# A change to a kernel

A Trainium2 kernel in raw Bass. Each change is traced through the code before it is run; then its result is given, and at the end why.

## The inputs

From the reference program:

~~~python
D_MODEL = 1024
BATCH = 1
SEQ = 512
DEPTH = 1
DEC_BATCH = 8
DEC_SEQ = 8
PAST_LEN = 4096
PAGE_SIZE = 128
N_META = 16
MLA_HEADS = 8
MLA_NOPE = 64
MLA_ROPE = 32
MLA_V = 64
MLA_KV_LORA = 256
MLA_Q_LORA = 768
MLA_SCALE = (MLA_NOPE + MLA_ROPE) ** -0.5
DSA_HEADS = 8
DSA_HEAD_DIM = 64
DSA_SCALE = DSA_HEAD_DIM ** -0.5
IDX_HEADS = 8
IDX_DIM = 64
TOPK_MAX = 256
D_FF = 2816
CONV_W = 3
ROPE_THETA = 10000.0
EPS = 1e-6
Q_BLOCK = 128
NEG_INF = -1e30
MIX_SIZES = (MLA_Q_LORA, MLA_KV_LORA, MLA_ROPE,
             DSA_HEADS * DSA_HEAD_DIM, DSA_HEADS * DSA_HEAD_DIM, DSA_HEADS * DSA_HEAD_DIM,
             IDX_HEADS * IDX_DIM, IDX_DIM, IDX_HEADS, D_MODEL, D_MODEL)
D_IN = (MLA_Q_LORA + MLA_KV_LORA + MLA_ROPE + 3 * DSA_HEADS * DSA_HEAD_DIM
        + IDX_HEADS * IDX_DIM + IDX_DIM + IDX_HEADS + 2 * D_MODEL)
kernel_name = 'mla_dsa_gated_hybrid_step'
~~~

The reference program's inputs, by name, type and shape:

~~~text
x_prompt: float32 [1, 512, 1024]
x_sample: float32 [8, 8, 1024]
cache_mla_ckv: float32 [1, 320, 128, 256]
cache_mla_kpe: float32 [1, 320, 128, 32]
cache_dsa_k: float32 [1, 320, 128, 8, 64]
cache_dsa_v: float32 [1, 320, 128, 8, 64]
cache_idx_k: float32 [1, 320, 128, 64]
state_ffn_conv: float32 [1, 8, 2, 2816]
page_table: int32 [8, 32]
meta_tokens: float32 [16, 1024]
norm1_g: float32 [1, 1024]
w_in: float32 [1, 1024, 5224]
g_q: float32 [1, 768]
g_kv: float32 [1, 256]
w_uq: float32 [1, 768, 8, 96]
w_uk: float32 [1, 256, 8, 64]
w_uv: float32 [1, 256, 8, 64]
w_br_a: float32 [1, 512, 1024]
w_br_b: float32 [1, 512, 1024]
w_o: float32 [1, 1024, 1024]
norm2_g: float32 [1, 1024]
w_ffn_g: float32 [1, 1024, 2816]
w_ffn_u: float32 [1, 1024, 2816]
ffn_conv_w: float32 [1, 3, 2816]
ffn_conv_b: float32 [1, 2816]
w_ffn_d: float32 [1, 2816, 1024]
final_g: float32 [1024]
~~~

## The kernel

This version passes the check below. Parts that the changes do not touch are left out, as marked.

~~~python
from contextlib import ExitStack
import numpy as np
import concourse.bass as bass
import concourse.mybir as mybir
F32 = mybir.dt.float32
I32 = mybir.dt.int32
U32 = mybir.dt.uint32
ACT = mybir.ActivationFunctionType
ALU = mybir.AluOpType
AX = mybir.AxisListType
D = 1024
KD = D // 128
NP = 528
# ... lines 14 to 16 left out
NS = NB * NT
H = 8
# ... lines 19 to 25 left out
NEG = -1e30
# ... lines 27 to 29 left out
DSA_SCALE = 64.0 ** -0.5
TOPK_P = 132
TOPK_S = 256
NTILE = 5
TW = [128, 128, 128, 128, 80]
NCOL = 592
LAST = 576
UP_A = 376
UP_B = NCOL - UP_A
C_CQ, C_CKV, C_KPE, C_QB, C_KB, C_VB, C_QI, C_KI, C_WI, C_GA, C_GB = (
# ... lines 40 to 61 left out
    def sem(self, signal):
        name = SHARED.get(signal, signal)
        if name not in self.sems:
            self.sems[name] = self.ctx.enter_context(self.nc.semaphore(name))
        return self.sems[name]
    def tick(self, signal, *key, by=1):
        name = SHARED.get(signal, signal)
        self.count[name] = self.count.get(name, 0) + by
        assert (signal, *key) not in self.now or not key, (signal, key)
        self.now[(signal, *key)] = self.count[name]
        self.last.sem, self.last.value = self.sem(signal), self.count[name]
        return by
    def upto(self, signal, *key):
        return 1 if self.values is None else self.values[(signal, *key)]
# ... lines 76 to 82 left out
        self.mem, self.at, self.end = mem, start, end
    def take(self, *shape, dtype=F32):
        n = int(np.prod(shape))
        assert self.at + n <= self.end, ("SBUF", shape, self.at + n - self.end)
        v = self.mem[:, self.at:self.at + n]
        self.at += n
        if dtype is not F32:
            v = v.bitcast(dtype)
        if len(shape) == 2:
            v = v.rearrange("p (a b) -> p a b", a=shape[0])
        elif len(shape) == 3:
            v = v.rearrange("p (a b c) -> p a b c", a=shape[0], b=shape[1])
        elif len(shape) == 4:
            v = v.rearrange("p (a b c d) -> p a b c d", a=shape[0], b=shape[1], c=shape[2])
        return v
def token_cols(m):
    return slice(128 * m, 128 * m + TW[m])
def trunk(nc, I, O, scratch, events):
    ctx = ExitStack()
    with ctx:
        S = Signals(nc, ctx, events)
        sem, tick, upto, same, last = S.sem, S.tick, S.upto, S.same, S.last
        mem = ctx.enter_context(nc.sbuf_tensor("mem", [128, 53200], F32))
        PS = ctx.enter_context(nc.psum_tensor("PS", [128, 8, 512], F32))
        K = Region(mem, 0, 31000)
        ident = K.take(128)
# ... lines 109 to 127 left out
        qbT, kbT, vb = K.take(4, NCOL), K.take(4, NCOL), K.take(5, 512)
        ql_s, qpe_s, qi_s = K.take(2, 512), K.take(512), K.take(512)
# ... lines 130 to 151 left out
        T = Region(mem, 53200 - TOPK_S - 64, 53200)
        slot_bias = T.take(TOPK_S)
        new_bias = T.take(8, 8)
        picks_at = A.at
        HALF = PAST // 2
        ROW = HALF + NT
        pick_scores = mem[:, picks_at:picks_at + ROW]
# ... lines 159 to 171 stand in the diff
        rows_at = P.at
        rows = P.take(5, 1024)
        q_wide = P.take(2, 512)
        prod_at = P.at
        prod = P.take(1024)
        v_sums = prod[:, 512:1024]
        dots_k = P.take(16, 64)
# ... lines 179 to 185 stand in the diff
        head_max, head_sum = P.take(8), P.take(8)
        C = Region(mem, K.at, rows_at)
        C2 = Region(mem, heads_at, qb_at)
        C3 = Region(mem, sel_at, picks_at)
        vb_at = qb_at + 2 * 4 * NCOL
# ... lines 191 to 220 left out
        o_mixT = mem[:, heads_at + 8192:heads_at + 8192 + KD * NCOL].rearrange("p (a b) -> p a b", a=KD)
        F1.take(8192 + KD * NCOL - 6 * 2048)
        h2T = mem[:, F1.at:F1.at + KD * NCOL].rearrange("p (a b) -> p a b", a=KD)
        F1.take(5, D)
        x2 = F1.take(5, D)
        hT_at = F2.at
        F2.take(KD, NCOL)
        up_at = F2.at
# ... lines 229 to 235 stand in the diff
        x_norm = mem[:, hT_at:hT_at + 2048].rearrange("p (a b) -> p a b", a=2)
        conv_out = mem[:, K.at:K.at + FF]
        conv_w = mem[:, K.at + FF:K.at + FF + 88]
        conv_rows = mem[:, K.at + FF + 96:K.at + FF + 96 + 128]
        last_two = mem[:, K.at + FF + 256:K.at + FF + 256 + 36].rearrange("p (a b) -> p a b", a=2)
# ... lines 241 to 254 left out
        banks, before = {}, {}
# ... lines 256 to 323 left out
        def load_w(sp, name):
# ... lines 325 to 334 left out
            else:
                at = {"c0": 0, "c1": 512, "g0": C_GA, "g1": C_GB, "g2": C_GA + 512, "g3": C_GB + 512}.get(name)
                at = chunk_at[name][0] if at is None else at
                sp.dma_start(dst, w[:, :, at:at + 512]).then_inc(sem(f"w_{name}_in"), tick(f"w_{name}_in", name, by=16))
# ... lines 339 to 349 left out
        def act_unit(act, u):
# ... lines 351 to 371 left out
            elif kind == "kl":
                act.copy(kT[0:64, :, 512:528], PS[0:64, b[0], 0:128].rearrange("p (h n) -> p h n", h=H)).then_inc(
                    sem("unit_act"), tick("unit_act", *u))
            elif kind == "ql":
                act.copy(ql_s[:, m, :].rearrange("p (b h t) -> p h b t", b=NB, h=H),
                                PS[:, b[0], :].rearrange("p (h b t) -> p h b t", h=H, b=NB)).then_inc(
# ... lines 378 to 384 left out
            elif kind == "gt":
# ... lines 386 to 388 left out
                act.activation(gate_out[:, m % 2, UP_A:NCOL], PS[:, b[1], 0:UP_B], ACT.Sigmoid).then_inc(
                    sem("unit_act"), tick("unit_act", *u))
        def act_turn(act, key):
# ... lines 392 to 394 left out
            cols = token_cols(m)
# ... lines 396 to 426 left out
        def rope(dve, link, dst, src, cos, sin, half):
# ... lines 428 to 430 left out
            wide = lambda t: t.unsqueeze(1).to_broadcast([n, h, t.shape[1]])
# ... lines 432 to 436 left out
        def dve_unit(dve, link, u):
# ... lines 438 to 467 left out
            elif kind == "cq":
# ... lines 469 to 473 left out
                dve.tensor_scalar(small[r, 32 + 2 * m:33 + 2 * m], small[r, 32 + 2 * m:33 + 2 * m], 1.0 / KVL,
                                         EPS, ALU.mult, ALU.add).then_inc(
# ... lines 476 to 486 left out
            elif kind == "uq":
# ... lines 488 to 497 left out
                if m == 4:
                    dve.wait_ge(sem("q_roped"), upto("q_roped", m, 1))
                    dve.wait_ge(sem("turned"), upto("turned", "qi", 4, 2))
                    dve.tensor_copy(dup[0:NS].rearrange("p h (a n) -> p h a n", a=4),
                                           q[0:NS, :, 64:96].unsqueeze(2).to_broadcast([NS, H, 4, 32])).then_inc(
# ... lines 503 to 516 left out
        def pe_unit(pe, u):
# ... lines 518 to 526 left out
            cols = token_cols(m) if kind not in ("kn", "kl", "ql", "wt", "gt") else None
# ... lines 528 to 568 left out
            elif kind == "vm":
                pe.wait_ge(sem("wuv_in"), upto("wuv_in", 0))
                cols = token_cols(m) if m < 4 else slice(LAST, LAST + 16)
                n = 128 if m < 4 else 16
                ins = groups(0, wuv, 2, ckvT, 512)
            elif kind == "gt":
                name = f"g{m // 4}"
                pe.wait_ge(sem(f"w_{name}_in"), upto(f"w_{name}_in", name))
                at = 128 * (m % 4)
# ... lines 578 to 619 left out
        def pe_sturn(pe, key, srcs, width, right=None):
# ... lines 621 to 623 left out
            bank = PS[:, sturn_bank(key), :].rearrange("p (a n) -> p a n", n=width)
# ... lines 625 to 642 left out
        def pe_index_turn(pe, n):
# ... lines 644 to 647 left out
            for i in range(2):
# ... lines 649 to 652 left out
                for q in range(4):
                    at = 128 * (4 * (2 * g + i) + q)
                    ins = pe.transpose(PS[:, 2 + i, 128 * q:128 * q + 128], ik_raw[b % 5][:, at:at + 128], ident)
                ins.then_inc(sem("ik_turned"), tick("ik_turned", n, i))
        def pe_index(pe):
            def dots(n):
# ... lines 659 to 666 left out
                first, second = ikT[:, 2 * (no % 2), :], ikT[:, 2 * (no % 2) + 1, :]
# ... lines 668 to 672 left out
            def weigh(n):
# ... lines 674 to 721 left out
        def dve_index(dve, link):
# ... lines 723 to 739 left out
            dve.tensor_tensor(wb.rearrange("p (b n) -> p b n", b=NB)[:, :, 0:NT],
                              same_t.unsqueeze(1).to_broadcast([128, NB, NT]),
                              PS[:, 4, 0:NB].unsqueeze(2).to_broadcast([128, NB, NT]), ALU.mult).then_inc(
# ... lines 743 to 746 left out
            dve.tensor_tensor(pick_scores[HI, HALF:ROW], PS[HI, 7, 0:NT], causal8[HI], ALU.add).then_inc(
# ... lines 748 to 787 left out
        def sp_heads(sp):
            sp.wait_ge(sem("turned_act"), upto("turned_act", "uq", 4, 1))
            sp.dma_start(scratch["qi"], mem[:, lent_end:qb_at]).then_inc(sem("heads_stored"), tick("heads_stored", by=16))
            sp.dma_start(scratch["qT"], flat(qT)[0:96]).then_inc(sem("heads_stored"), tick("heads_stored", by=16))
            sp.wait_ge(sem("unit_act"), upto("unit_act", "kl", 0))
            sp.dma_start(scratch["kT"], flat(kT)[0:96]).then_inc(sem("heads_stored"), tick("heads_stored", by=16))
            sp.wait_ge(sem("unit_act"), upto("unit_act", "vm", 4))
            sp.dma_start(scratch["vm"][:, 0:2048], flat(vm)[:, 0:2048]).then_inc(
                sem("heads_stored"), tick("heads_stored", by=16))
            sp.dma_start(scratch["vm"][0:16, 2048:2560], flat(vm)[0:16, 2048:2560]).then_inc(
                sem("heads_stored"), tick("heads_stored", by=16))
        def sp_gates(sp):
# ... lines 800 to 802 left out
            for i, (j, ft) in enumerate(gate_tiles):
                sp.wait_ge(sem("unit_act"), upto("unit_act", "gt", i))
                sp.dma_start(scratch["gates"][:, j, ft, :], gate_out[:, i % 2, :]).then_inc(
# ... lines 806 to 827 left out
        def pe_latent(pe):
            phase_a_done(pe)
            def turn(b, k):
# ... lines 831 to 927 left out
        def act_latent(act):
            phase_a_done(act)
            def exp(b):
                row = row_scores[b % 2]
                act.wait_ge(sem("neg_max"), upto("neg_max", b))
                act.activation(row, row, ACT.Exp, bias=col[:, b % 2, 0:1], accum_out=col[:, b % 2, 1:2]).then_inc(
# ... lines 934 to 939 left out
            def dots(b):
# ... lines 941 to 965 left out
                if b == NB - 1:
                    act.dma_start(vb[:, 0:4, :], O["new_v_p"][0, 0, 0:512].rearrange("(m p) h d -> p m (h d)", p=128)
                                  ).then_inc(sem("vb_back"), tick("vb_back", by=16))
                    act.dma_start(flat(qT)[0:96], scratch["qT"]).then_inc(sem("heads_back"), tick("heads_back", by=16))
                    act.dma_start(flat(vm)[:, 0:2048], scratch["vm"][:, 0:2048]).then_inc(
                        sem("heads_back"), tick("heads_back", by=16))
                    act.dma_start(flat(vm)[0:16, 2048:2560], scratch["vm"][0:16, 2048:2560]).then_inc(
                        sem("heads_back"), tick("heads_back", by=16))
            def outputs(b):
# ... lines 975 to 981 left out
                act.activation(st[:, 5:7], st[:, 0:4:2], ACT.Exp, bias=st[:, 4:5], scale=-1.0).then_inc(
# ... lines 983 to 1014 left out
        def find_rows(dve, link, i):
# ... lines 1016 to 1037 left out
            elif i == NPG + 1:
                dve.scalar_tensor_tensor(out=phys[q], in0=phys[q], scalar=float(PAGE), in1=off_f[q],
                                                op0=ALU.mult, op1=ALU.add).then_inc(
# ... lines 1041 to 1044 left out
            elif i < NPG + 2 + NT:
                j = i - NPG - 2
                link(dve.tensor_scalar(hit[q], off_f[q], float(j), None, ALU.is_equal))
                link(dve.tensor_reduce(new_hit[q, j:j + 1], hit[q], AX.X, ALU.max))
            else:
# ... lines 1050 to 1055 stand in the diff
            dve.tensor_tensor(fold, ident[:, 0:64], ident[:, 64:128], ALU.add).then_inc(
                sem("fold_ready"), tick("fold_ready"))
# ... lines 1058 to 1073 left out
            for b in range(NB):
                row, cm, cl = row_scores[b % 2], chunk_max[:, b % 2, :], col[:, b % 2, :]
                for c in range(5):
                    at = 5 * b + c + 1
# ... lines 1078 to 1083 left out
                    if c < 4:
                        dve.wait_ge(sem("scored"), upto("scored", b, c))
                        dve.tensor_reduce(cm[:, c:c + 1], row[:, 512 * c:512 * c + 512], AX.X, ALU.max).then_inc(
# ... lines 1087 to 1089 left out
                dve.scalar_tensor_tensor(out=row[0:64, HALF:ROW], in0=PS[0:64, 0, 0:NT],
                                                scalar=MLA_SCALE, in1=causal8[0:64], op0=ALU.mult, op1=ALU.add).then_inc(
                    sem("new_scored"), tick("new_scored", b))
                dve.wait_ge(last.sem, last.value)
                link(dve.tensor_reduce(cm[:, 4:5], row[:, HALF:ROW], AX.X, ALU.max))
                link(dve.tensor_reduce(cl[:, 11:12], cm, AX.X, ALU.max))
                dve.tensor_scalar(cl[:, 0:1], cl[:, 11:12], -1.0, None, ALU.mult).then_inc(
                    sem("neg_max"), tick("neg_max", b))
            top(NB - 1)
# ... lines 1099 to 1130 stand in the diff
        pturn_no = {t: i + 1 for i, t in enumerate(pturns)}
        def q_cols(m):
            return slice(128 * m, 128 * m + 128) if m < 4 else slice(LAST, LAST + 16)
        def scores_at(g):
            b = banks_p[g]
            return PS[:, b[0], :] if len(b) == 1 else PS[:, b[0]:b[0] + 2, :].rearrange("p a b -> p (a b)")
        def group_read(eng, g):
            eng.wait_ge(sem("relu_p_done" if g[0] == "i" else "masked"), upto("relu_p_done" if g[0] == "i" else "masked", g))
# ... lines 1139 to 1142 left out
        def pe_prompt(pe):
            phase_c_done(pe)
            def score(x):
                kind, m, i = x
                cols = [(slice(0, min(KEYS[m], 512)),) * 2]
# ... lines 1148 to 1157 left out
                for to, key_cols in cols:
                    for g in heads_of(x):
                        h = g[2]
                        par = slice(64 * (h % 2), 64 * (h % 2) + 64)
                        if kind == "i":
                            q, keys = qiT[par, h // 2, q_cols(m)], kiT[par]
                        elif kind == "b":
                            q, keys = qbT[par, h // 2, q_cols(m)], kbT[par, h // 2]
                        else:
                            q, keys = qT[0:96, h, q_cols(m)], kT[0:96, h]
# ... lines 1168 to 1170 left out
            def turn(t, srcs):
# ... lines 1172 to 1174 left out
                bank = PS[:, 4 + n % 2, :]
                at = 0
# ... lines 1177 to 1183 left out
            def turn_probs(g):
# ... lines 1185 to 1187 left out
                turn(("P", g), [probs[0:w, n % 4, a:a + k] for a, k in tiles_of(m)])
            def weigh(x):
# ... lines 1190 to 1192 left out
                pe.wait_ge(sem("pturn_out"), upto("pturn_out", ("P", heads_of(x)[1])))
                if n >= 4:
                    pe.wait_ge(sem("o_out"), upto("o_out", pairs_p[n - 4]))
# ... lines 1196 to 1216 left out
            def weigh_rows(x):
# ... lines 1218 to 1226 left out
                for f in range(2):
                    for p in range(4):
                        ins = pe.matmul(PS[32 * p:32 * p + H, 1, 128 * i:128 * i + 128], p_sel[:, f, q, :],
                                        v[:, f, 128 * p:128 * p + 128], start=f == 0, stop=f == 1)
# ... lines 1231 to 1239 stand in the diff
            act.wait_ge(sem("heads_stored"), upto("heads_stored"))
            act.dma_start(flat(kT)[0:96], scratch["kT"]).then_inc(sem("heads_back"), tick("heads_back", by=16))
            act.dma_start(mem[:, lent_end:qb_at], scratch["qi"]).then_inc(sem("qi_back"), tick("qi_back", by=16))
            phase_c_done(act)
            act.copy(oT_a[:, :, 512:512 + NS], oT_s)
# ... lines 1245 to 1255 left out
            def exp(g):
# ... lines 1257 to 1260 left out
                act.activation(probs[0:w, n % 4, 0:KEYS[m]], probs[0:w, n % 4, 0:KEYS[m]], ACT.Exp,
                                      bias=st[:, 0:1], scale=-1.0, accum_out=st[:, 2:3]).then_inc(
# ... lines 1263 to 1270 left out
            def out(g):
# ... lines 1272 to 1275 left out
                if n >= 4:
                    act.wait_ge(sem("o_done"), upto("o_done", pair_of(steps_p[n - 4])))
                bank = PS[:, 4 + pturn_no[t] % 2, :]
# ... lines 1279 to 1283 left out
            def output_out(x):
                kind, m, i = x
                w, n = QW[m], pair_no[x]
                act.wait_ge(sem("o_done"), upto("o_done", x))
                act.copy((oT_a if kind == "a" else oT_b)[:, i, q_cols(m)],
# ... lines 1289 to 1295 stand in the diff
                    for g in heads_of(x):
                        exp(g)
                    for q in [q for q in range(3, NS, 4) if v_step[q] == n]:
# ... lines 1299 to 1313 left out
        def dve_prompt(dve, link):
            phase_c_done(dve)
            def invert(g):
# ... lines 1317 to 1319 left out
                dve.reciprocal(st[:, 3:4], st[:, 2:3]).then_inc(sem("inverted_p"), tick("inverted_p", g))
# ... lines 1321 to 1326 left out
            added = 0
            def add_rows(g):
                dve.wait_ge(sem("v_turned"), upto("v_turned", g))
                dve.wait_ge(sem("o_new_out"), upto("o_new_out"))
                c = slice(4 * g, 4 * g + 4)
                for par in range(2):
                    r = slice(64 * par, 64 * par + 64)
                    ins = dve.tensor_tensor(oT_b[r, :, 512 + 4 * g:516 + 4 * g],
                                            PS[r, 3, :].rearrange("p (q n) -> p n q", q=4)[:, par:par + 103:34, :],
                                            prod[r, 0:512].rearrange("p (a b q) -> p b a q", a=4, b=2)[:, par, :, c],
                                            ALU.add)
                ins.then_inc(sem("o_b_out"), tick("o_b_out", g))
            dve.wait_ge(sem("mask_in"), upto("mask_in"))
            dve.memset(score_acc[:, 0:4], DUMMY)
            def sum_index(g):
                kind, m, h = g
                w, keys = QW[m], KEYS[m]
# ... lines 1344 to 1356 left out
                if h == H - 1:
# ... lines 1358 to 1360 left out
                    link(dve.tensor_tensor(acc[:, d:keys], acc[:, d:keys], wide_tri[0:w, 512:512 + keys - d],
                                           ALU.add))
            def mask_scores(g):
                kind, m, h = g
                w, keys, n = QW[m], KEYS[m], step_no[g]
                if kind == "a" or m == 0:
# ... lines 1367 to 1373 stand in the diff
                    dve.wait_ge(sem("pturned"), upto("pturned", ("P", steps_p[n - 4])))
                dve.tensor_tensor_reduce(probs[0:w, n % 4, 0:keys], scores_at(g)[0:w, 0:keys], mask, scale, -NEG,
                                                ALU.add, ALU.min, stat[0:w, n % 6, 0:1]).then_inc(
                    sem("masked"), tick("masked", g))
            def pick(g):
                kind, m, h = g
                w, keys = QW[m], KEYS[m]
                rounds = TOPK_P // 8 + 1
                all_s = score_acc[0:w, 0:4 + keys]
                for _ in range(rounds * h // H, rounds * (h + 1) // H):
# ... lines 1384 to 1396 stand in the diff
                for g in heads_of(x):
                    mask_scores(g)
                if picking:
                    pick(heads_of(x)[0])
# ... lines 1401 to 1408 stand in the diff
                    add_rows(added)
                    added += 1
            for g in range(added, NS // 4):
                add_rows(g)
            same(("o_b_ready",), ("o_b_out", NS // 4 - 1))
        def score_rows(dve, q):
# ... lines 1415 to 1418 left out
            dve.tensor_tensor(k, k, q_wide[:, q % 2, :].unsqueeze(1).to_broadcast([128, 2, 512]), ALU.mult).then_inc(
                sem("k_used"), tick("k_used", q))
            dve.wait_ge(last.sem, last.value)
            dve.tensor_reduce(dots_k[:, :, q], rows[:, q % 5, :].rearrange("p (a d) -> p a d", d=64), AX.X, ALU.add).then_inc(
                sem("k_scored"), tick("k_scored", q))
        def sp_prompt(sp):
            phase_c_done(sp)
            wait_stored(sp, "vb")
            sp.dma_start(vb_last[0:16], O["new_v_p"][0, 0, 512:528].rearrange("l h d -> l (h d)")).then_inc(
# ... lines 1428 to 1442 left out
                                      bass.IndirectOffsetOnAxis(ap=row_no[:, f, q:q + 1], axis=0)).then_inc(
                    sem(f"rows_in{q % 5}"), tick(f"rows_in{q % 5}", *((name, q) if f else ()), by=16))
# ... lines 1445 to 1467 stand in the diff
            for h in range(H):
                p = h // 2
                ins = pe.matmul(PS[:, 7, 64 * h:64 * h + 64], vb[0:NS, 4, 128 * p:128 * p + 128], p_new[0:NS, h, :],
                                start=True, stop=True)
            ins.then_inc(sem("o_new_done"), tick("o_new_done"))
# ... lines 1473 to 1479 stand in the diff
                                PS[:, f, :].rearrange("p (h q) -> p h q", h=H)).then_inc(
                    sem("sel_out"), tick("sel_out", f))
            act.wait_ge(sem("sel_turned"), upto("sel_turned", 2))
            act.copy(p_new[0:NS], PS[0:NS, 2, :].rearrange("p (h q) -> p h q", h=H)).then_inc(
                sem("sel_out"), tick("sel_out", 2))
            act.wait_ge(sem("o_new_done"), upto("o_new_done"))
# ... lines 1486 to 1515 stand in the diff
        up_pieces = [(kind, p) for p in range(NF // 2) for kind in ("g", "u")]
        down_pieces = [(n, p) for n in range(2) for p in range(6)]
        pieces = [("up", x) for x in up_pieces] + [("down", x) for x in down_pieces]
        piece_no = {x: i for i, x in enumerate(pieces)}
        def piece_slot(x):
            return w_slots[:, piece_no[x] % 6, :]
        def x_rows(m):
            if m == 0:
                return [(slice(0, NM), None), (slice(NM, 128), slice(0, 128 - NM))]
            if m < 4:
                return [(slice(0, 128), slice(128 * m - NM, 128 * m + 128 - NM))]
            return [(slice(NS, NS + 16), slice(512 - NM, 512))]
        def load_back(sp, u):
# ... lines 1529 to 1535 stand in the diff
                sem(f"gates_in{i % 4}"), tick(f"gates_in{i % 4}", u, by=16))
        def sp_merge(sp):
            br = [I[x][0].rearrange("(k p) n -> p k n", p=128) for x in ("w_br_a", "w_br_b")]
            for u in mix_units[0:4]:
                load_back(sp, u)
            sp.wait_ge(sem("o_done"), upto("o_done", ("a", 3, H // 2 - 1)))
            for n in range(2):
# ... lines 1543 to 1548 stand in the diff
                sp.dma_start(w_out[:, n], I["w_o"][0].rearrange("(k p) n -> p k n", p=128)
                                    [:, :, 512 * n:512 * n + 512]).then_inc(
                    sem("w_out_in"), tick("w_out_in", by=16))
            for m in range(NTILE):
                for part, src in x_rows(m):
                    rows_in = I["meta_tokens"] if src is None else I["x_prompt"][0, src, :]
# ... lines 1555 to 1568 stand in the diff
                if 4 <= i < 6:
                    sp.wait_ge(sem("out_dots"), upto("out_dots", (1, 4)))
# ... lines 1571 to 1592 left out
            for m in range(NTILE):
                sp.wait_ge(sem("y_ready"), upto("y_ready", m))
                for part, dst in x_rows(m):
                    if dst is not None:
                        sp.dma_start(O["y_prompt"][0, dst, :], x2[part, m, :]).then_inc(
# ... lines 1598 to 1604 left out
        def pe_merge(pe):
            for g in groups_p[-3:]:
                group_read(pe, g)
            for t in pturns[-2:]:
# ... lines 1609 to 1625 stand in the diff
                for j in range(2):
                    if m >= 2:
# ... lines 1628 to 1648 left out
        def pe_ffn(pe):
            pe.transpose(PS[:, 6, 0:88], conv_rows[0:88], ident[0:88, 0:88]).then_inc(
# ... lines 1651 to 1653 left out
            def last_rows(f):
# ... lines 1655 to 1657 left out
                pe.transpose(PS[0:18, 7, 0:128], last_two[:, f % 2, :], ident).then_inc(
                    sem("conv_turned"), tick("conv_turned", f))
            for f in range(NF):
# ... lines 1661 to 1665 left out
                pe.transpose(PS[:, 6, 0:16], conv_state[0:16, 128 * f:128 * f + 128], ident[0:16, 0:16]).then_inc(
# ... lines 1667 to 1712 left out
        def act_merge(act):
# ... lines 1714 to 1723 left out
            for f in range(NF + 1):
                if f < NF:
# ... lines 1726 to 1742 left out
                    act.copy(cp[:, 514:530], PS[:, b + 2, 576 - UP_A:UP_B]).then_inc(
# ... lines 1744 to 1768 left out
        def mean(dve, m, name):
            dve.wait_ge(sem(name + "_squared"), upto(name + "_squared", m))
            dve.tensor_scalar(small[0:TW[m], m:m + 1], small[0:TW[m], m:m + 1], 1.0 / D, EPS, ALU.mult,
                                     ALU.add).then_inc(
                sem(name + "_mean"), tick(name + "_mean", m))
# ... lines 1774 to 1793 stand in the diff
                    dve.wait_ge(sem("out_dots"), upto("out_dots", (n, m)))
                    x = x2[0:TW[m], m, 512 * n:512 * n + 512]
                    dve.tensor_tensor(x, x, PS[0:TW[m], 4 + 2 * (m % 2) + n, :], ALU.add).then_inc(
# ... lines 1797 to 1820 left out
            for f in range(NF):
# ... lines 1822 to 1849 left out
                dve.tensor_tensor(upT[:, f, 576:592], sg[:, 512:NP], tail[:, 576 - UP_A:UP_B], ALU.mult).then_inc(
                    sem("gated"), tick("gated", f))
            for n in range(2):
                for m in range(NTILE):
                    dve.wait_ge(sem("y_dots"), upto("y_dots", n, m))
                    x = x2[0:TW[m], m, 512 * n:512 * n + 512]
                    dve.tensor_tensor(x, x, PS[0:TW[m], (5 * n + m) % 8, :], ALU.add).then_inc(
# ... lines 1857 to 1868 left out
        def _(sp):
            sp.dma_start(ident, I["c_ident"]).then_inc(sem("ident_in"), tick("ident_in", by=16))
# ... lines 1871 to 1966 left out
        def _(dve):
# ... lines 1968 to 1977 left out
            for m in range(NTILE):
                r = slice(0, TW[m])
                dve.wait_ge(sem("x_squared"), upto("x_squared", m))
                dve.tensor_scalar(small[r, m:m + 1], small[r, m:m + 1], 1.0 / D, EPS, ALU.mult, ALU.add).then_inc(
# ... lines 1982 to 2012 left out
        def _(pe):
            pe.wait_ge(sem("ident_in"), upto("ident_in"))
            def turn(key, srcs, name="turned"):
# ... lines 2016 to 2018 left out
                bank = PS[:, turn_bank[key], :].rearrange("p (a n) -> p a n", a=4)
# ... lines 2020 to 2066 left out
    def link(ins):
        ins.then_inc(S.sem("chain_dve"), S.tick("chain_dve"))
        eng.wait_ge(S.last.sem, S.last.value)
# ... lines 2070 to 2072 left out
def flat(v):
    return v.rearrange("p a b -> p (a b)")
# ... lines 2075 to 2126 left out
~~~

## The check

Each version is built for the chip and then run in the instruction-level simulator with its race detector on. The run must end, and the outputs must be finite and agree with the reference within bounds. A version can fail by a data race, a semaphore race, a deadlock, NaN or inf, wrong values, a read of memory that it has not written, or a refusal by the build. The simulator fills memory that was never written with NaN and refuses most reads of bytes that still belong to an earlier tile.

## Change 1, to the kernel above

~~~diff
--- before.py
+++ after.py
@@ -159,13 +159,14 @@
         assert picks_at + ROW <= 53200 - TOPK_S - 64
         P = Region(mem, K.at, 53200 - TOPK_S - 64)
         oT_a, oT_b = P.take(4, NCOL), P.take(4, NCOL)
-        P.take(368)
+        P.take(112)
         score_acc = P.take(4 + NP)
-        mask_s = P.take(NP)
+        mask_last, mask_1, mask_3 = P.take(NP), P.take(256), P.take(512)
+        mask_of = {4: mask_last, 1: mask_1, 2: mask_last, 3: mask_3}
         probs = P.take(4, NP)
         probs_T = P.take(4, 512)
         relu_p = P.take(2, NP)
-        vb_last = P.take(512)
+        vb_last = qpe_s
         wi_last = P.take(8)
         stat = P.take(6, 4)
         top8_p = P.take(8)
@@ -179,7 +180,9 @@
         sel_at = P.at
         p_sel = P.take(2, 64, 8)
         p_new = P.take(8, 64)
-        s_sel = P.take(H, TOPK_S + NS)
+        s_sel_at = P.at
+        s_sel = P.take(H // 2, TOPK_S + NS)
+        P.take(4 * NCOL - (H // 2) * (TOPK_S + NS))
         page, phys, hit = picked_up, picked_at, picked_at_up
         row_no = mem[:, picks_at + ROW:picks_at + ROW + 128].bitcast(U32).rearrange("p (a b) -> p a b", a=2)
         wide_tri = mem[:, tables_at:tables_at + 640]
@@ -229,7 +232,7 @@
         upT = F2.take(NF, NCOL)
         branch_w = [[w_slots[:, 2 * n + j, :] for j in range(2)] for n in range(2)]
         conv_state = F2.take(FF)
-        gates = flat(s_sel)[:, 0:4 * NCOL].rearrange("p (a b) -> p a b", a=4)
+        gates = mem[:, s_sel_at:s_sel_at + 4 * NCOL].rearrange("p (a b) -> p a b", a=4)
         F4 = Region(mem, hT_at, hT_at + KD * NCOL)
         conv_in, conv_sum, conv_sig = F4.take(2, 610), F4.take(2, NCOL), F4.take(2, NCOL)
         g_row = F4.take(D)
@@ -1050,6 +1053,8 @@
                 link(dve.tensor_tensor(new_bias[q], same_b[q].unsqueeze(2).to_broadcast([NS, 8, 8]),
                                        new_hit[q].unsqueeze(1).to_broadcast([NS, 8, 8]), ALU.mult))
                 link(dve.tensor_scalar(new_bias[q], new_bias[q], 1.0, -NEG, ALU.subtract, ALU.mult))
+                link(dve.tensor_copy(new_bias[NS:128], new_bias[q]))
+                link(dve.tensor_copy(slot_bias[NS:128], slot_bias[q]))
         def dve_latent(dve, link):
             phase_a_done(dve)
             dve.memset(flat3(qpe_z), 0.0).then_inc(sem("zeroed"), tick("zeroed"))
@@ -1099,32 +1104,46 @@
             divide(NB - 1)
         KEYS = [128, 256, 384, 512, NP]
         QW = [128, 128, 128, 128, 16]
-        TILES_P = [4, 0, 1, 2, 3]
-        pairs_p = [(kind, m, i) for m in TILES_P for kind in ("ab" if m else "ba") for i in range(H // 2)]
+        TILES_P = [("a", 4), ("b", 4), ("a", 1), ("a", 0), ("a", 2), ("b", 0), ("a", 3), ("b", 1), ("b", 2), ("b", 3)]
+        pairs_p = [(kind, m, i) for kind, m in TILES_P for i in range(H // 2)]
         pair_no = {x: n for n, x in enumerate(pairs_p)}
         heads_of = lambda x: [(x[0], x[1], 2 * x[2]), (x[0], x[1], 2 * x[2] + 1)]
         pair_of = lambda g: (g[0], g[1], g[2] // 2)
         steps_p = [g for x in pairs_p for g in heads_of(x)]
         step_no = {g: i for i, g in enumerate(steps_p)}
         v_cost = [{4: 0, 0: 3, 1: 5, 2: 6, 3: 8}[x[1]] for x in pairs_p]
+        late = 4 * TILES_P.index(("b", 1))
+        parts = [(ft, c) for ft in range(KD) for c in range(2)]
+        parts_at = {late + 4 + n: parts[2 * n:2 * n + 2] for n in range(8)}
+        part_cols = [slice(0, UP_A), slice(UP_A, NCOL)]
         v_upto = [NS * sum(v_cost[:n + 1]) // sum(v_cost) for n in range(len(pairs_p))]
         v_step = {q: next(n for n in range(len(pairs_p)) if v_upto[n] > q) for q in range(NS)}
-        index_pair = {8 * t + 4 + i: ("i", TILES_P[t + 1], i) for t in range(4) if TILES_P[t + 1] for i in range(4)}
-        pe_order = [("score", ("i", TILES_P[0], i)) for i in range(4)]
+        index_pair = {4 * TILES_P.index(host) + i: ("i", m, i)
+                      for host, m in ((("b", 4), 1), (("a", 0), 2), (("b", 0), 3)) for i in range(4)}
+        pe_order = [("score", ("i", 4, i)) for i in range(4)]
         for n, x in enumerate(pairs_p + [None] * 2):
             if x:
                 pe_order.append(("score", x))
+                if n in parts_at:
+                    pe_order.append(("part", parts_at[n][0]))
                 pe_order += [("v", (q,)) for q in range(NS) if v_step[q] == n]
             if n >= 2:
                 pe_order.append(("weigh", pairs_p[n - 2]))
             if n in index_pair:
                 pe_order.append(("score", index_pair[n]))
+            if n in parts_at:
+                pe_order.append(("part", parts_at[n][1]))
             if 1 <= n < len(pairs_p) + 1:
                 pe_order += [("turn", g) for g in heads_of(pairs_p[n - 1])]
         groups_p = [g for what, x in pe_order if what == "score" for g in heads_of(x)]
         banks_p, bank_before = {}, {}
         for n, g in enumerate(groups_p):
-            banks_p[g] = [2 * (n % 2), 2 * (n % 2) + 1] if g[1] == 4 else [(0, 2, 7)[n % 3]]
+            if g[1] == 4:
+                banks_p[g] = [2 * (n % 2), 2 * (n % 2) + 1]
+            elif g[0] == "b" and pair_no[pair_of(g)] >= late:
+                banks_p[g] = [(0, 7)[n % 2]]
+            else:
+                banks_p[g] = [(0, 2, 7)[n % 3]]
             bank_before[g] = [e for e in (next((e for e in groups_p[n - 1::-1] if b in banks_p[e]), None)
                                           for b in banks_p[g]) if e] if n else []
         pturns = [("P", g) for what, g in pe_order if what == "turn"]
@@ -1231,9 +1250,24 @@
                 ins.then_inc(sem("v_used"), tick("v_used", q))
                 if i == 0 and g:
                     turn_v(g - 1)
+            def part(x):
+                ft, c = x
+                pe.wait_ge(sem(f"branch_w_in{ft // 4}"), upto(f"branch_w_in{ft // 4}"))
+                if x == parts[0]:
+                    group_read(pe, [g for g in groups_p if 2 in banks_p[g]][-1])
+                    pe.wait_ge(sem("o_out"), upto("o_out", ("a", 3, H // 2 - 1)))
+                else:
+                    before = parts[parts.index(x) - 1]
+                    pe.wait_ge(sem("mixed"), upto("mixed", before[0], 0, before[1]))
+                w = branch_w[ft // 4][0][:, :, 128 * (ft % 4):128 * (ft % 4) + 128]
+                cols = part_cols[c]
+                for k in range(4):
+                    ins = pe.matmul(PS[:, 2, 0:cols.stop - cols.start], w[:, k, :], oT_a[:, k, cols],
+                                    start=k == 0, stop=k == 3)
+                ins.then_inc(sem("branch_dots"), tick("branch_dots", ft, 0, c))
             pe_sparse(pe)
             for kind, g in pe_order:
-                {"score": score, "turn": turn_probs, "weigh": weigh, "v": weigh_rows}[kind](g)
+                {"part": part, "score": score, "turn": turn_probs, "weigh": weigh, "v": weigh_rows}[kind](g)
             turn_v(NS // 4 - 1)
         def act_prompt(act):
             act.wait_ge(sem("o_lat_done"), upto("o_lat_done", NB - 1))
@@ -1289,7 +1323,7 @@
                                 PS[:, 6, 128 * (n % 4):128 * (n % 4) + w]).then_inc(
                     sem("o_out"), tick("o_out", x))
             for n in range(4):
-                for g in heads_of(("i", TILES_P[0], n)):
+                for g in heads_of(("i", 4, n)):
                     relu(g)
             for n, x in enumerate(pairs_p + [None] * 2):
                 if x:
@@ -1367,7 +1401,7 @@
                     d = 512 - min(128 * m, 512)
                     mask = wide_tri[0:w, d:d + keys]
                 else:
-                    mask = mask_s[0:w, 0:keys]
+                    mask = mask_of[m][0:w, 0:keys]
                 scale = -MLA_SCALE if kind == "a" else -DSA_SCALE
                 dve.wait_ge(sem("scored_p"), upto("scored_p", g))
                 if n >= 4:
@@ -1384,13 +1418,23 @@
                     link(dve.max(top8_p[0:w], all_s))
                     link(dve.match_replace(all_s, top8_p[0:w], all_s, TAKEN))
                 if h == H - 1:
-                    link(dve.tensor_scalar(mask_s[0:w, 0:keys], score_acc[0:w, 4:4 + keys], -2e38, NEG,
+                    mask = mask_of[m]
+                    link(dve.tensor_scalar(mask[0:w, 0:keys], score_acc[0:w, 4:4 + keys], -2e38, NEG,
                                            ALU.is_gt, ALU.mult))
                     d = min(128 * m, 512)
-                    link(dve.tensor_tensor(mask_s[0:w, d:keys], mask_s[0:w, d:keys],
+                    link(dve.tensor_tensor(mask[0:w, d:keys], mask[0:w, d:keys],
                                            wide_tri[0:w, 512:512 + keys - d], ALU.add))
+            def mix_part(x):
+                ft, c = x
+                i = mix_no[ft, 0]
+                if c == 0:
+                    dve.wait_ge(sem(f"gates_in{i % 4}"), upto(f"gates_in{i % 4}", (ft, 0)))
+                dve.wait_ge(sem("branch_dots"), upto("branch_dots", ft, 0, c))
+                cols = part_cols[c]
+                dve.tensor_tensor(o_mixT[:, ft, cols], gates[:, i % 4, cols], PS[:, 2, 0:cols.stop - cols.start],
+                                  ALU.mult).then_inc(sem("mixed"), tick("mixed", ft, 0, c))
             for n in range(4):
-                for g in heads_of(("i", TILES_P[0], n)):
+                for g in heads_of(("i", 4, n)):
                     sum_index(g)
             for n, x in enumerate(pairs_p):
                 picking = x[0] == "a" and x[1]
@@ -1401,8 +1445,15 @@
                 if n in index_pair:
                     for g in heads_of(index_pair[n]):
                         sum_index(g)
+                if n in parts_at:
+                    mix_part(parts_at[n][0])
                 for g in heads_of(x):
                     invert(g)
+                if n in parts_at:
+                    while 4 * added + 8 < NS and v_step[4 * added + 8] <= n:
+                        add_rows(added)
+                        added += 1
+                    mix_part(parts_at[n][1])
                 if picking:
                     pick(heads_of(x)[1])
                 while 4 * added + 4 < NS and v_step[4 * added + 4] < n:
@@ -1445,23 +1496,23 @@
         def pe_sparse(pe):
             for h in range(H):
                 par = slice(64 * (h % 2), 64 * (h % 2) + 64)
-                ins = pe.matmul(PS[0:NS, 4 + h % 2, 64 * (h // 2):64 * (h // 2) + 64], qbT[par, h // 2, 512:512 + NS],
+                ins = pe.matmul(PS[par, 4 + h % 2, 64 * (h // 2):64 * (h // 2) + 64], qbT[par, h // 2, 512:512 + NS],
                                 kbT[par, h // 2, 512:512 + NS], start=True, stop=True)
             ins.then_inc(sem("new_dots"), tick("new_dots"))
             pe.wait_ge(sem("k_scored"), upto("k_scored", NS - 1))
-            for i in range(4):
-                for n in range(4):
-                    ins = pe.transpose(PS[0:NS, i, 128 * n:128 * n + 128], dots_k[:, 4 * i + n, :], ident)
-                ins.then_inc(sem("dots_turned"), tick("dots_turned", i))
+            for f in range(2):
+                for p in range(H // 2):
+                    a = H * f + 2 * p
+                    ins = pe.transpose(PS[:, f, 128 * p:128 * p + 128],
+                                       dots_k[:, a:a + 2, :].rearrange("p a q -> p (a q)"), ident)
+                ins.then_inc(sem("dots_turned"), tick("dots_turned", f))
             pe.wait_ge(sem("sel_probs"), upto("sel_probs"))
             for f in range(2):
-                for h in range(H):
-                    ins = pe.transpose(PS[:, f, 64 * h:64 * h + 64], s_sel[0:NS, h, 128 * f:128 * f + 128],
-                                       ident[0:NS, 0:NS])
+                for p in range(H // 2):
+                    ins = pe.transpose(PS[:, f, 128 * p:128 * p + 128], s_sel[:, p, 128 * f:128 * f + 128], ident)
                 ins.then_inc(sem("sel_turned"), tick("sel_turned", f))
-            for h in range(H):
-                ins = pe.transpose(PS[0:NS, 2, 64 * h:64 * h + 64], s_sel[0:NS, h, TOPK_S:TOPK_S + NS],
-                                   ident[0:NS, 0:NS])
+            for p in range(H // 2):
+                ins = pe.transpose(PS[0:NS, 2, 128 * p:128 * p + 128], s_sel[:, p, TOPK_S:TOPK_S + NS], ident)
             ins.then_inc(sem("sel_turned"), tick("sel_turned", 2))
             for f in range(3):
                 pe.wait_ge(sem("sel_out"), upto("sel_out", f))
@@ -1473,7 +1524,7 @@
             pe.wait_ge(sem("o_new_out"), upto("o_new_out"))
         def act_sparse(act):
             act.wait_ge(sem("sel_shifted"), upto("sel_shifted"))
-            act.activation(s_sel[0:NS], s_sel[0:NS], ACT.Exp).then_inc(sem("sel_exped"), tick("sel_exped"))
+            act.activation(s_sel, s_sel, ACT.Exp).then_inc(sem("sel_exped"), tick("sel_exped"))
             for f in range(2):
                 act.wait_ge(sem("sel_turned"), upto("sel_turned", f))
                 act.copy(p_sel[:, f].rearrange("p q h -> p h q"),
@@ -1486,30 +1537,29 @@
             act.wait_ge(sem("k_scored"), upto("k_scored", NS - 1))
             act.copy(prod[:, 0:512], PS[:, 7, :]).then_inc(sem("o_new_out"), tick("o_new_out"))
         def dve_sparse(dve, link):
-            q = slice(0, NS)
             dve.wait_ge(sem("new_dots"), upto("new_dots"))
-            bias = new_bias[q].rearrange("p a b -> p (a b)").unsqueeze(1).to_broadcast([NS, 4, NS])
             for par in range(2):
-                dve.scalar_tensor_tensor(out=s_sel[q, par:H:2, TOPK_S:TOPK_S + NS],
+                q = slice(NS * par, NS * par + NS)
+                bias = new_bias[q].rearrange("p a b -> p (a b)").unsqueeze(1).to_broadcast([NS, 4, NS])
+                dve.scalar_tensor_tensor(out=s_sel[q, :, TOPK_S:TOPK_S + NS],
                                          in0=PS[q, 4 + par, 0:256].rearrange("p (h k) -> p h k", h=4),
                                          scalar=DSA_SCALE, in1=bias, op0=ALU.mult, op1=ALU.add)
-            for i in range(4):
-                f, h0 = i // 2, 4 * (i % 2)
-                dve.wait_ge(sem("dots_turned"), upto("dots_turned", i))
-                link(dve.scalar_tensor_tensor(out=s_sel[q, h0:h0 + 4, 128 * f:128 * f + 128],
-                                              in0=PS[q, i, :].rearrange("p (h k) -> p h k", h=4), scalar=DSA_SCALE,
-                                              in1=slot_bias[q, 128 * f:128 * f + 128].unsqueeze(1)
-                                              .to_broadcast([NS, 4, 128]), op0=ALU.mult, op1=ALU.add))
-            wide = lambda v: v[q].unsqueeze(2).to_broadcast([NS, H, TOPK_S + NS])
-            link(dve.tensor_reduce(head_max[q], s_sel[q], AX.X, ALU.max))
-            dve.tensor_tensor(s_sel[q], s_sel[q], wide(head_max), ALU.subtract).then_inc(
+            for f in range(2):
+                dve.wait_ge(sem("dots_turned"), upto("dots_turned", f))
+                link(dve.scalar_tensor_tensor(out=s_sel[:, :, 128 * f:128 * f + 128],
+                                              in0=PS[:, f, :].rearrange("p (h k) -> p h k", h=4), scalar=DSA_SCALE,
+                                              in1=slot_bias[:, 128 * f:128 * f + 128].unsqueeze(1)
+                                              .to_broadcast([128, 4, 128]), op0=ALU.mult, op1=ALU.add))
+            wide = lambda v: v.unsqueeze(2).to_broadcast([128, 4, TOPK_S + NS])
+            link(dve.tensor_reduce(head_max[:, 0:4], s_sel, AX.X, ALU.max))
+            dve.tensor_tensor(s_sel, s_sel, wide(head_max[:, 0:4]), ALU.subtract).then_inc(
                 sem("sel_shifted"), tick("sel_shifted"))
             dve.wait_ge(sem("sel_exped"), upto("sel_exped"))
-            link(dve.tensor_reduce(head_sum[q], s_sel[q], AX.X, ALU.add))
-            link(dve.reciprocal(head_sum[q], head_sum[q]))
-            dve.tensor_tensor(s_sel[q], s_sel[q], wide(head_sum), ALU.mult).then_inc(
+            link(dve.tensor_reduce(head_sum[:, 0:4], s_sel, AX.X, ALU.add))
+            link(dve.reciprocal(head_sum[:, 0:4], head_sum[:, 0:4]))
+            dve.tensor_tensor(s_sel, s_sel, wide(head_sum[:, 0:4]), ALU.mult).then_inc(
                 sem("sel_probs"), tick("sel_probs"))
-        mix_units = [(ft, j) for ft in range(KD) for j in range(2)]
+        mix_units = [(ft, j) for j in range(2) for ft in range(KD)]
         mix_no = {x: i for i, x in enumerate(mix_units)}
         branch_w = [[b.rearrange("p (k n) -> p k n", k=4) for b in half] for half in branch_w]
         w_out = mem[:, rows_at:rows_at + 8192].rearrange("p (n k c) -> p n k c", n=2, k=KD)
@@ -1529,7 +1579,8 @@
             ft, j = u
             i = mix_no[u]
             if i >= 4:
-                sp.wait_ge(sem("mixed"), upto("mixed", *mix_units[i - 4]))
+                ft0, j0 = mix_units[i - 4]
+                sp.wait_ge(sem("mixed"), upto("mixed", ft0, j0, 1))
             else:
                 sp.wait_ge(sem("o_new_done"), upto("o_new_done"))
             sp.dma_start(gates[:, i % 4, :], scratch["gates"][:, j, ft, :]).then_inc(
@@ -1543,6 +1594,8 @@
                 for i in range(2):
                     sp.dma_start(branch_w[n][i], br[i][:, :, 512 * n:512 * n + 512]).then_inc(
                         sem(f"branch_w_in{n}"), tick(f"branch_w_in{n}", by=16))
+            for u in mix_units[4:12]:
+                load_back(sp, u)
             sp.wait_ge(sem("o_b_ready"), upto("o_b_ready"))
             sp.wait_ge(sem("o_out"), upto("o_out", pairs_p[-1]))
             for n in range(2):
@@ -1555,14 +1608,14 @@
                     sp.dma_start(x2[part, m, :], rows_in).then_inc(sem("x_back"), tick("x_back", by=16))
             sp.dma_start(x2[0:NS, 4, :], I["x_sample"].rearrange("b t d -> (b t) d")).then_inc(
                 sem("x_back"), tick("x_back", by=16))
-            for u in mix_units[4:]:
+            for u in mix_units[12:]:
                 load_back(sp, u)
-            sp.wait_ge(sem("branch_dots"), upto("branch_dots", *mix_units[-1]))
+            sp.wait_ge(sem("branch_dots"), upto("branch_dots", *mix_units[-1], 1))
             sp.dma_start(conv_rows[0:66], I["ffn_conv_w"][0].rearrange("j (f p) -> (j f) p", p=128)).then_inc(
                 sem("conv_in"), tick("conv_in", by=16))
             sp.dma_start(conv_rows[66:88], I["ffn_conv_b"].rearrange("a (f p) -> (a f) p", p=128)).then_inc(
                 sem("conv_in"), tick("conv_in", by=16))
-            sp.wait_ge(sem("mixed"), upto("mixed", *mix_units[-1]))
+            sp.wait_ge(sem("mixed"), upto("mixed", *mix_units[-1], 1))
             sp.dma_start(conv_state[0:16], I["state_ffn_conv"][0].rearrange("b j f -> (b j) f")).then_inc(
                 sem("conv_in"), tick("conv_in", by=16))
             for i, x in enumerate(pieces):
@@ -1609,17 +1662,17 @@
                 pe.wait_ge(sem("pturn_out"), upto("pturn_out", t))
             pe.wait_ge(sem("o_out"), upto("o_out", pairs_p[-1]))
             pe.wait_ge(sem("o_b_ready"), upto("o_b_ready"))
-            for i, (ft, j) in enumerate(mix_units):
-                pe.wait_ge(sem(f"branch_w_in{ft // 4}"), upto(f"branch_w_in{ft // 4}"))
-                if i >= 3:
-                    pe.wait_ge(sem("mixed"), upto("mixed", *mix_units[i - 3]))
+            for ft, j in mix_units[KD:]:
+                i = mix_no[ft, j]
+                ft0, j0 = mix_units[i - 3]
+                pe.wait_ge(sem("mixed"), upto("mixed", ft0, j0, 1))
                 w = branch_w[ft // 4][j][:, :, 128 * (ft % 4):128 * (ft % 4) + 128]
                 for bank, c in zip(mix_banks(i), (slice(0, UP_A), slice(UP_A, NCOL))):
                     for k in range(4):
-                        ins = pe.matmul(PS[:, bank, 0:c.stop - c.start], w[:, k, :], (oT_a, oT_b)[j][:, k, c],
+                        ins = pe.matmul(PS[:, bank, 0:c.stop - c.start], w[:, k, :], oT_b[:, k, c],
                                         start=k == 0, stop=k == 3)
-                ins.then_inc(sem("branch_dots"), tick("branch_dots", ft, j))
-            pe.wait_ge(sem("mixed"), upto("mixed", *mix_units[-1]))
+                ins.then_inc(sem("branch_dots"), tick("branch_dots", ft, j, 1))
+            pe.wait_ge(sem("mixed"), upto("mixed", *mix_units[-1], 1))
             pe.wait_ge(sem("w_out_in"), upto("w_out_in"))
             def h2_turn(m):
                 pe.wait_ge(sem("x_normed"), upto("x_normed", m))
@@ -1774,20 +1827,15 @@
         def mix(dve, link, ft, j):
             i = mix_no[ft, j]
             dve.wait_ge(sem(f"gates_in{i % 4}"), upto(f"gates_in{i % 4}", (ft, j)))
-            dve.wait_ge(sem("branch_dots"), upto("branch_dots", ft, j))
+            dve.wait_ge(sem("branch_dots"), upto("branch_dots", ft, j, 1))
             g, o = gates[:, i % 4, :], o_mixT[:, ft, :]
             first, second = mix_banks(i)
-            to = g if j else o
-            dve.tensor_tensor(to[:, 0:UP_A], g[:, 0:UP_A], PS[:, first, 0:UP_A], ALU.mult)
-            ins = dve.tensor_tensor(to[:, UP_A:NCOL], g[:, UP_A:NCOL], PS[:, second, 0:UP_B], ALU.mult)
-            if j == 0:
-                ins.then_inc(sem("mixed"), tick("mixed", ft, j))
-                return
-            link(ins)
-            dve.wait_ge(sem("mixed"), upto("mixed", ft, 0))
-            dve.tensor_tensor(o, o, g, ALU.add).then_inc(sem("mixed"), tick("mixed", ft, j))
+            dve.tensor_tensor(g[:, 0:UP_A], g[:, 0:UP_A], PS[:, first, 0:UP_A], ALU.mult)
+            link(dve.tensor_tensor(g[:, UP_A:NCOL], g[:, UP_A:NCOL], PS[:, second, 0:UP_B], ALU.mult))
+            dve.wait_ge(sem("mixed"), upto("mixed", ft, 0, 1))
+            dve.tensor_tensor(o, o, g, ALU.add).then_inc(sem("mixed"), tick("mixed", ft, j, 1))
         def dve_merge(dve, link):
-            for u in mix_units:
+            for u in mix_units[KD:]:
                 mix(dve, link, *u)
             def add_x(m):
                 for n in range(2):
~~~

### Trace

1. Hunks in order.
- Layout: pad 368→112, `mask_s` becomes `mask_last`, `mask_1`, `mask_3`, and `vb_last` aliases `qpe_s`. `s_sel` becomes 4×320, padded to 2368, and `gates` sits on `s_sel_at`.
- `find_rows`: copies `new_bias` and `slot_bias` into partitions 64–127.
- Schedule: new `TILES_P`, `parts_at`, `index_pair`, and banks (0,7) for late pairs.
- PE: `part` uses bank 2, `branch_w`, `oT_a`, `branch_dots`.
- DVE: `mask_of`, `mix_part`, and an earlier `add_rows`.
- Sparse: two heads are packed on 128 partitions.
- Merge: `mix_units` goes j-major, with gate loads 4..11 moved before `o_b_ready`. `pe_merge` and `mix` handle only j=1.

2. Layout. From the pad through `vb_last`, the changed fields before were 368+532+528+512 = 1940 words; now they are 112+532+528+256+512 = 1940. So `wi_last`, `rows_at` and `sel_at` stay put. `s_sel` took 2560 words and now takes 1280 plus a pad of 1088 = 2368 = 4·592, exactly the gates. `head_max` and `head_sum` move down 192 and stay past the gates. Nothing grows.

3. Does the shortened pad expose live bytes? `score_acc` starts 256 words lower. Its writers follow `phase_c_done(dve)`, and sums follow `relu_p_done`, which Activation raises after its copy of `oT_s`. The early `memset(score_acc[:, 0:4])` follows `phase_c_done` and `mask_in`. The buffers laid in region `C` are left out, so no overlap can be shown.

4. `vb_last = qpe_s`. It is written by SP after `phase_c_done(sp)`, into rows 0:16 of a [128,512] buffer. The latent phase is the natural reader of the old contents. The body of that wait is left out; the printed order shows no later reader of `qpe_s`.

5. Masks. Pair ranges: a4 0–3, b4 4–7, a1 8–11, a0 12–15, a2 16–19, b0 20–23, a3 24–27, b1 28–31, b2 32–35, b3 36–39. Index scores for 1, 2, 3 are summed in b4, a0 and b0, none of which picks (`x[0] == "a" and x[1]`). Each sum starts after the preceding pick ends: a4, a1, a2. Does tile 2 destroy tile 4's mask? It is written at pair 19, after b4's last read at pair 7 on the same engine. Widths 256, 512, 384 and 528 fit.

6. Sparse scores. For odd h the matmul writes `PS[64:128, 5, ...]` with K rows 64–127 and M=64; even h writes bank 4. So row tiles never share a bank. DVE reads `PS[q, 4 + par, 0:256]` on the same halves. The transpose of `dots_k[:, a:a + 2, :]` with a = 8f+2p puts head 2p on rows 0–63 and 2p+1 on rows 64–127, column 128p+slot; `s_sel[:, p, 128f+slot]` matches. Transposing back gives column 128p+64·par+q = 64h+q, as the `(h q)` copy expects. All 128 rows are filled: bias rows 64–127 come from the two linked copies, `dots_turned` fills both 128-column blocks and `new_dots` the last 64. Exp, maximum and sum cover [128,4,320].

7. Bank plan late. `late` = 28, so scores there use 0 and 7; rows use 1 and 3, turns 4 and 5, weigh 6, parts 2. The first part runs `group_read` on the last group in bank 2 and waits `o_out` of ("a",3,3). Later parts wait `mixed` of the previous one. Widths 376 and 216 fit one bank. The Trainium skill says an accumulation needs its first matmul to clear the bits; `start=k == 0` does so, and only one group is open in bank 2.

8. Is `oT_a` complete for the parts? All "a" pairs end at 27, and Activation's sample-column copy precedes them. The first part is at n=32, after `weigh` of 27 on PE at n=29. So the wait cannot starve.

9. Does `o_mixT` overwrite live operands? It spans heads_at+8192 to +12928. The printed stores imply qT 4736, kT 4224 (columns to 528) and vm 2560 before the qi block, which ends at `qb_at`. That gives 14480 if those fill the region, so `qbT`, `kbT` and `vb` lie beyond. MLA operands die with pair 27 and index queries with b0 at 23. The exact layout is left out; the sizes favour no overlap.

10. Deadlock through `add_rows`? Per-pair costs sum to 176, so b3 advances about 2.9 rows and b2 about 2.2: at most one multiple of four per step. At v(4g), PE runs `turn_v(g-1)`, presumably needing `o_b_out` g−2. It stands before part 1 of that step. DVE must therefore issue `add_rows(g-2)` before `mix_part(parts_at[n][1])`. With added = g−2 the loop tests `v_step[4g] <= n`, exactly this case. Part 0 stands before the v rows, and `mix_part` 0 before `invert`. At step 31 the b1 rate of 1.8 leaves v(4g−4) at least two steps back, so the old loop has already added. The last additions follow the loop.

11. Activation in that chain: the row copy for q=4g−1 follows `exp(n)`, which needs `masked(n)`, issued first in DVE's step. Turns of n−1 come after part 1, and `invert(n)` does not depend on them. No cycle closes.

12. Gate loads. Unit 4 waits `mixed` (0,0,1), and so on to unit 11, which waits (7,0,1); all are ticked by the parts. The loads now precede `o_b_ready`, and DVE reaches that only after the parts, so SP waits in the needed order. Slot ft%4 is reloaded only after its c=1 read. The first four wait `o_new_done`, past the transposes of `s_sel`.

13. Merge start. Unit 8 waits only `mixed` (5,0,1), while its banks could include 2. Is (7,0,1) still being read? `pe.wait_ge(sem("o_b_ready"), ...)` comes first, and the last `add_rows` follows every `mix_part` on DVE. In j=1, `link` and the wait on (ft,0,1) precede the add. `SHARED` is left out, so a semaphore clash cannot be judged.

14. No fault follows from the printed lines. The riskiest new access is `mix_part` on bank 2 and `o_mixT` amid the b pairs. It is closed by the `branch_dots` wait in `mix_part` and, for the next part's write of bank 2, by the `mixed` wait in `part`, with `v_step[4 * added + 8] <= n` keeping it from deadlock. Residual risk lies in unseen aliases of the pad and `qpe_s`. The forecast is that it will pass.

Verdict before the run: it passes the check (chance of passing: 73 in 100).

### Result

The version passed the check. It also gave the right result on a Trainium2 chip.

## Why change 1 passed

A near version deadlocked:

~~~text
DeadlockException: Deadlock detected!
simulate(): machine quiescent with 42 timeline(s) still parked — deadlock:
  core 0 I-12121: parked on SemWait { wait: SyncWait { sync_type: semaphore, id: 163, ant_name: Some("o_b_out"), wait_mode: sem_ge_imm, wait_value: Some(13), wait_reg: None }, receive_overhead_ns: 29 }
  core 0 I-1598: parked on SemWait { wait: SyncWait { sync_type: semaphore, id: 206, ant_name: Some("v_used"), wait_mode: sem_ge_imm, wait_value: Some(58), wait_reg: None }, receive_overhead_ns: 8 }
[cut]
~~~

From that version to this one:

~~~diff
--- before.py
+++ after.py
@@ -1451,4 +1451,7 @@
                     invert(g)
                 if n in parts_at:
+                    while 4 * added + 8 < NS and v_step[4 * added + 8] <= n:
+                        add_rows(added)
+                        added += 1
                     mix_part(parts_at[n][1])
                 if picking:
~~~

The easiest place to break is the cross-wait between the parts and the row additions. With `v_cost` summing to 176, `v_upto` is 52, 55, 58, 61 at pairs 35 to 38. So `v_step[52]` is 36, `v_step[56]` is 37 and `v_step[60]` is 38.

At pair 37 TensorE issues the weighted rows before the second part. After row 56 comes `turn_v(g - 1)`, with g = 14, while VectorE stands before `mix_part(parts_at[n][1])`. The older loop tests `v_step[4 * added + 4] < n`. For `add_rows(12)` that is 36 < 36 at pair 36, false; at pair 37 it is true, but only after the second `mix_part`.

The near version stops there. The wait on `o_b_out` 13 is the thirteenth addition, `add_rows(12)`. The wait on `v_used` 58 fits row 56 being the last counted. The message names no engine and the body of `turn_v` is left out, so TensorE as the first waiter is likely.

The added `v_step[4 * added + 8] <= n` reads 37 <= 37 and issues `add_rows(12)` before that wait; at pair 38 it does the same for `add_rows(13)`. The rule comes from the code and the message: before an engine waits on its partner's signal, it must issue what that partner awaits from it ahead of that signal.

The trace in hindsight. Step 10 decided it: it found that VectorE "must therefore issue `add_rows(g-2)` before" the second `mix_part`, and the near run's 13 agrees, with g = 14. Step 10 presumed the wait inside `turn_v`, and the message supports it. Steps 3, 4, 9 and 13 rested on left-out lines: the pad's aliases, the old readers of `qpe_s`, the room under `o_mixT` and `SHARED`. The simulator's pass settles them for the check, and the separate correct chip run is evidence for the chip.

To carry over. When work from a later phase is interleaved into two engines' loops, list for each added wait what the partner must issue first, and compute the step at which the existing loop issues it. Here a strict `< n` after the wait came too late at pair 37, and would have come too late again at pair 38.
